# A change to a kernel

A Trainium2 kernel in Tile. Each change is traced through the code before it is run; then its result is given, and at the end why.

## The inputs

From the reference program:

~~~python
D_MODEL = 1024
BATCH = 1
SEQ = 256
DEPTH = 2
GRID_W = 64
CTX_LEN = 256
HEAD_DIM = 64
A_HEADS = 8
A_KV_HEADS = 2
B_HEADS = 8
NB_KH_MAX = 8
NB_KW = 16
C_HEADS = 16
C_KV_HEADS = 2
C_WINDOW = 128
Q_BLOCK = 128
D_FF = 2816
CONV_W = 3
ROPE_THETA = 10000.0
LN_EPS = 1e-5
RMS_EPS = 1e-6
NEG = -1e30
DN_ALPHA = (2 * DEPTH) ** 0.25
DN_BETA = (8 * DEPTH) ** -0.25
N_EVEN = (DEPTH + 1) // 2
N_ODD = DEPTH // 2
A_Q = A_HEADS * HEAD_DIM
A_KV = A_KV_HEADS * HEAD_DIM
B_W = B_HEADS * HEAD_DIM
EVEN_IN = A_Q + 2 * A_KV + 3 * B_W
EVEN_MIX = A_Q + B_W
C_Q = C_HEADS * HEAD_DIM
C_KV = C_KV_HEADS * HEAD_DIM
ODD_IN = C_Q + 2 * C_KV
ODD_MIX = C_Q
CHUNK = 64
EPS = 1e-6
MLA_HEADS = 6
MLA_Q_RANK = 256
MLA_KV_RANK = 128
MLA_NOPE = 64
MLA_ROPE = 32
MLA_V = 64
DIFF_HEADS = 6
DIFF_QK = 32
DIFF_V = 2 * DIFF_QK
CH_HEADS = 4
CH_HD = 64
CH_LEFT = 8
CH_BAND = (CH_LEFT + 1) * CHUNK
REL_MAX = 256
N_REL = REL_MAX + CHUNK
MLA_WIDTH = MLA_HEADS * MLA_V
DIFF_WIDTH = DIFF_HEADS * DIFF_V
def setup_inputs(seed=0):
    out = dict(first_inputs(seed))
    for name, value in second_inputs(seed + 1).items():
        if name != "x":
            out[name + "_2"] = value
    return out
def setup_inputs(seed=0):
    import zlib
    import numpy as np
    out = dict(_drawn_inputs(seed))
    spreads = {}
    factors = {'ev_q_gain': 8.0,
     'ev_k_gain': 8.0,
     'ev_rpb': 8.0,
     'od_sink': 8.0,
     'ffn_conv_b': 6.391,
     'attn_norm_2': 4.201,
     'mla_q_norm_2': 8.0,
     'mla_kv_norm_2': 6.359,
     'diff_norm_2': 32.078,
     'mla_out_norm_2': 23.999,
     'chunk_out_norm_2': 26.579,
     'ffn_norm_2': 7.429,
     'ffn_conv_b_2': 6.984,
     'final_norm_2': 26.992}
    for name, (base, spread) in spreads.items():
        noise = np.random.default_rng([zlib.crc32(name.encode()), seed]).standard_normal(out[name].shape)
        drawn = base * np.exp(spread * noise) if base else spread * noise
        out[name] = __import__('jax').numpy.asarray(drawn.astype(out[name].dtype))
    for name, factor in factors.items():
        out[name] = (out[name] * factor).astype(out[name].dtype)
    return out
~~~

## The kernel

This version passes the check below. Parts that the changes do not touch are left out, as marked.

~~~python
import math
from contextlib import ExitStack
import numpy as np
import concourse.bass as bass
import concourse.tile as tile
from concourse import mybir
from concourse._compat import with_exitstack
F32 = mybir.dt.float32
F32R = mybir.dt.float32r
I32 = mybir.dt.int32
AF = mybir.ActivationFunctionType
ALU = mybir.AluOpType
AX = mybir.AxisListType
P = 128
DM = 1024
KC = 8
DFF = 2816
NFF = 22
ALPHA = 4.0 ** 0.25
# ... lines 20 to 23 left out
    half = 32
# ... lines 25 to 32 left out
    first = np.zeros((128, 416), np.float32)
# ... lines 34 to 53 left out
def kernel_body(ctx: ExitStack, tc: tile.TileContext, I, out, dbg=None):
    nc = tc.nc
    dbg = dbg or {}
    const = ctx.enter_context(tc.tile_pool(name="const", bufs=1))
    stream = ctx.enter_context(tc.tile_pool(name="stream", bufs=1))
    stat = ctx.enter_context(tc.tile_pool(name="stat", bufs=1))
    uid = [0]
    def nm(s):
        uid[0] += 1
        return f"{s}{uid[0]}"
    nwork = {}
    work_pool = [None, None]
    def work_phase(**bufs):
        if work_pool[0] is not None:
            work_pool[0].close()
        nwork.clear()
        nwork.update(bufs)
        work_pool[0] = ExitStack()
        work_pool[1] = work_pool[0].enter_context(tc.tile_pool(name=nm("work"), bufs=1, reuse_waits="tile"))
    def wtile(tag, shape, dt):
        return work_pool[1].tile([P] + list(shape), dt, tag=tag, bufs=nwork[tag], name=nm(tag))
    nbank = {}
    bank_pool = [None, None]
    def psum_phase(**bufs):
# ... lines 78 to 82 left out
        bank_pool[1] = bank_pool[0].enter_context(tc.tile_pool(
            name=nm("psum"), bufs=1, space=bass.MemoryType.PSUM, reuse_waits="tile"))
    ctx.callback(lambda: [p[0].close() for p in (work_pool, bank_pool) if p[0]])
    def bt(shape, dt=F32):
        return wtile("b", shape, dt)
    def mt(shape, dt=F32):
        return wtile("m", shape, dt)
    def sm(shape, dt=F32):
        return wtile("s", shape, dt)
    def at(shape, dt=F32R):
        return stream.tile([P] + list(shape), dt, tag="a", bufs=8, name=nm("a"))
    def xt():
        return stream.tile([P, DM], F32, tag="x", bufs=4, name=nm("x"))
    def st(n):
        return stat.tile([P, n], F32, tag="st", bufs=36, name=nm("st"))
    def pt(tag="t"):
        tag = "acc" if tag == "s" and nbank.get("s") == 0 else tag
        return bank_pool[1].tile([P, 512], F32, tag=tag, bufs=nbank[tag], name=nm("ps_" + tag))
    def attention_banks():
        psum_phase(acc=4, s=0, t=3, o=1)
    def ffn_banks():
        psum_phase(acc=4, t=4)
# ... lines 105 to 111 stand in the diff
        return ct(shape, dt, name, const1)
    DVE, ACT = mybir.EngineType.DVE, mybir.EngineType.Activation
    def ordered(*engines):
        return tc.manual_schedule(engines=set(engines))
    turn = [0]
    def ev(o, i, act=1, dve=1):
        turn[0] += 1
        if turn[0] % (act + dve) < act:
            nc.scalar.copy(o, i)
        else:
            nc.vector.tensor_copy(o, i)
    def TT(o, a, b, op, e=None):
        (e or nc.vector).tensor_tensor(o, a, b, op=op)
    def STT(o, a, s, b, op0, op1):
        nc.vector.scalar_tensor_tensor(o, a, s, b, op0=op0, op1=op1)
    def f(x):
        return x.bitcast(F32)
    def wraw(src, r0, nr, c0, w):
# ... lines 130 to 141 stand in the diff
            self.T, self.npk = T, 512 // T
            self.tiles = [at([self.npk, 2, T]) for _ in range((nkc + self.npk - 1) // self.npk)]
        def hi(self, kc, sl=slice(None)):
            return self.tiles[kc // self.npk][:, kc % self.npk, 0, sl]
        def lo(self, kc, sl=slice(None)):
            return self.tiles[kc // self.npk][:, kc % self.npk, 1, sl]
    def tok(t):
        return slice(t * P, (t + 1) * P)
    def prod_tok(act, nkc, src, c0, w, toks, use):
        per = max(1, min(nkc, 1024 // w))
        while nkc % per:
            per -= 1
        toks = list(toks)
        wts = {}
        for t0 in range(0, len(toks), 2):
            tt = toks[t0:t0 + 2]
            ps = {t: pt("acc") for t in tt}
            for k0 in range(0, nkc, per):
                if t0 == 0:
                    wts[k0] = wload(src, k0 * P, per, c0, w)
                hi, lo = wts[k0]
                prod_part(act, nkc, ps, k0, per, hi, lo, w)
            for t in tt:
                use(t, ps[t])
# ... lines 166 to 183 left out
    perm64 = kfirst[:, 256:384]
    selcol = kfirst[:, 384:416]
    def rsqrt(o, v):
        n = v.shape[-1]
        nc.gpsimd.tensor_tensor(o, v, nhalf if n == 1 else nhalf.to_broadcast([P, n]), op=ALU.pow)
    def tr(o, i, n=P):
        nc.tensor.transpose(o, i, ident[:n, :n])
# ... lines 191 to 196 left out
        src = I["x"] if t < 2 else I["ctx"]
        nc.gpsimd.dma_start(x, src[0, (t % 2) * P:(t % 2 + 1) * P, :])
        xin.append(x)
    cTw = c1([KC, 64], F32, "cTw")
# ... lines 201 to 217 left out
        p_ = pt()
# ... lines 219 to 222 left out
    adab = c1([96], F32, "adab")
    cols(adab, [r128(I["ada_b"], "l (k p) -> (l k) p")], 96)
    lncol = c1([64], F32, "lncol")
# ... lines 226 to 228 left out
    gates = c1([DM], F32, "gates")
    nc.gpsimd.memset(gates, 0.0)
    for l in range(2):
        for gi, kind in enumerate((2, 5)):
            r = 2 * (2 * l + gi)
            nc.gpsimd.dma_start(
                gates[r:r + 2, :], I["ada_b"][l:l + 1, kind * DM:(kind + 1) * DM].to_broadcast([2, DM]))
# ... lines 236 to 269 stand in the diff
        nc.vector.tensor_copy(sel, selcol[:, r:r + 1].to_broadcast([P, P]))
        g = bt([DM])
        for half in range(2):
            p_ = pt()
            nc.tensor.matmul(p_, sel, gates[:, half * 512:half * 512 + 512], start=True, stop=True)
            ev(g[:, half * 512:half * 512 + 512], p_)
        return g
    GB = c1([3, 2, 8, 2], F32, "GB")
    def make_gb(idx, lnrow, l, ks, kb):
        g_, b_ = lngc[:, lnrow, :], lnbc[:, lnrow, :]
        gb = g_.unsqueeze(2).to_broadcast([P, 8, 2])
        bb = b_.unsqueeze(2).to_broadcast([P, 8, 2])
        s1, sh = mcol[:, l, ks], mcol[:, l, kb]
        TT(GB[:, idx, 0], s1, gb, ALU.mult)
        TT(GB[:, idx, 1], s1, bb, ALU.mult)
        TT(GB[:, idx, 1], GB[:, idx, 1], sh, ALU.add)
    def to_actT(dst, pairs, affine, t0=0):
        def split(k2, tf):
            sl = slice(t0, t0 + 256)
            if dst.npk == 2:
                nc.scalar.copy(dst.tiles[k2][:, :, 0, :], tf)
                TT(dst.tiles[k2][:, :, 1, :], tf, f(dst.tiles[k2][:, :, 0, :]), ALU.subtract)
            else:
                for kk in range(2):
                    kc = 2 * k2 + kk
                    nc.scalar.copy(dst.hi(kc, sl), tf[:, kk])
                    TT(dst.lo(kc, sl), tf[:, kk], f(dst.hi(kc, sl)), ALU.subtract)
        last = None
        with ordered(DVE, ACT):
            for k2 in range(4):
                p_ = pt()
                pv = p_.rearrange("p (k t) -> p k t", k=2)
                for kk in range(2):
                    for i, x in enumerate(pairs):
                        kc = 2 * k2 + kk
                        tr(pv[:, kk, i * P:(i + 1) * P], x[:, kc * P:(kc + 1) * P])
                tf = sm([2, 256])
                for kk in range(2):
                    m, a = affine(2 * k2 + kk)
                    if kk == 0:
                        if a is None:
                            nc.scalar.mul(tf[:, kk], pv[:, kk], m)
                        else:
                            nc.scalar.activation(tf[:, kk], pv[:, kk], AF.Identity, bias=a, scale=m)
                    else:
                        if a is None:
                            nc.vector.tensor_scalar(tf[:, kk], pv[:, kk], m, None, op0=ALU.mult)
                        else:
                            nc.vector.tensor_scalar(tf[:, kk], pv[:, kk], m, a, op0=ALU.mult, op1=ALU.add)
                if last:
# ... lines 320 to 328 stand in the diff
                ada_chunk(*fillers.pop(0))
    xT = ActT(8, 512)
    for w in range(2):
        to_actT(xT, xin[2 * w:2 * w + 2],
                lambda kc, w=w: (mcol[:, 0, 1, kc, w:w + 1], mcol[:, 0, 0, kc, w:w + 1]), t0=256 * w)
    maskB = c1([256], F32, "maskB")
    nc.gpsimd.dma_start(maskB, I["k_once"][:, 0:256])
    maskW = c1([2, 256], F32R, "maskW")
    cm = ct([384], F32R, "cm")
    for dst, o, w in ((maskW.rearrange("p b k -> p (b k)"), 256, 512), (cm, 768, 384)):
        r_ = sm([w])
        nc.gpsimd.dma_start(r_, I["k_once"][:, o:o + w])
# ... lines 341 to 346 stand in the diff
        nc.scalar.mul(hi, src, scale)
        STT(lo, src, scale, f(hi), ALU.mult, ALU.subtract)
    def k_split(nh, src, scale):
        d, lo = sm([nh, 128], F32R), sm([nh * 64], F32R)
        nc.scalar.mul(d.rearrange("p h (a d) -> p h a d", a=2), src.unsqueeze(2).to_broadcast([P, nh, 2, 64]), scale)
        STT(lo.rearrange("p (h d) -> p h d", d=64), src, scale, f(d[:, :, 0:64]), ALU.mult, ALU.subtract)
        return d, lo
    def k_transposed(src, nh, kk_dst, klo_dst, scale=1.0):
        d, lo = k_split(nh, src, scale)
        p_ = pt()
        for i in range(nh):
            tr(p_[:, i * P:(i + 1) * P], f(d[:, i, :]))
        pv = p_.rearrange("p (h q) -> p h q", q=P)
        for dst, a, b in kk_dst:
            ev(dst, pv[:, a:b, :])
        p_ = pt()
        for i in range(nh // 2):
            tr(p_[:, i * P:(i + 1) * P], f(lo[:, i * P:(i + 1) * P]))
        ev(klo_dst, p_[:, 0:nh // 2 * P].rearrange("p (h q) -> p h q", q=P))
    def transposes(pd, nk, heads_n):
# ... lines 367 to 369 left out
        for h0 in range(0, heads_n, per):
            hs = list(range(h0, min(heads_n, h0 + per)))
# ... lines 372 to 382 left out
    def pv_pair(ops, col, pts, vs):
        nkb = pts[0].shape[1]
        for kb in range(nkb):
            for s in range(2):
                nc.tensor.matmul(ops[64 * s:64 * s + 64, col:col + P], vs(s, kb), pts[s][:, kb, :],
                                 start=(kb == 0), stop=(kb == nkb - 1))
    def o_to_tok(ops, npair, rs, dst):
        w = npair * P
        u = sm([512])
        ev(u[:, :w], ops[:, :w])
        p_ = pt()
        for i in range(npair):
# ... lines 395 to 412 stand in the diff
    nc.gpsimd.tensor_copy(g10[:, 9, :], g10[:, 8, :])
    def rope(dst, src, nh, t, alloc):
        c = cosT[:, t, :].unsqueeze(1).to_broadcast([P, nh, 64])
        tmp = alloc([nh, 64])
        sv = src.rearrange("p h (a b i) -> p h a b i", a=2, b=2)
        tv = tmp.rearrange("p h (a b i) -> p h a b i", a=2, b=2)
        sn = sinT[:, t, :].rearrange("p (a b i) -> p a b i", a=2, b=2)
        for b in range(2):
            TT(tv[:, :, :, b, :], sv[:, :, :, 1 - b, :],
               sn[:, :, b, :].unsqueeze(1).to_broadcast([P, nh, 2, 16]), ALU.mult, nc.gpsimd if b else nc.vector)
        TT(dst, src, c, ALU.mult)
        TT(dst, dst, tmp, ALU.add)
    W = I["ev_w_in"][0]
    vA = sm([4, 128])
# ... lines 427 to 472 stand in the diff
        rsum = st(2 * n)
# ... lines 474 to 491 stand in the diff
            for i in range(nh):
                j = (i % 2) * per + i // 2
                o = 2 * i0 + i
                nc.scalar.activation(pd[:, i, :], view(i), AF.Exp, bias=nmx[:, j:j + 1], accum_out=rsum[:, o:o + 1])
            pts = transposes(pd, nk, nh)
            for ip in range(per):
                pv_pair(ops, (i0 + ip) * P, pts[2 * ip:2 * ip + 2],
# ... lines 499 to 571 stand in the diff
        return g
    def ln_token(halves, xres, gate):
        tt = bt([DM])
        stats = stat.tile([P, 2, 6], F32, tag="bn", bufs=4, name=nm("bn"))
        for hh in range(2):
            sl = slice(hh * 512, hh * 512 + 512)
            TT(tt[:, sl], halves[hh], gate[:, sl], ALU.mult)
            STT(tt[:, sl], xres[:, sl], ALPHA, tt[:, sl], ALU.mult, ALU.add)
            nc.vector.bn_stats(stats[:, hh, :], tt[:, sl])
        mv = st(2)
        nc.vector.bn_aggr(mv, stats)
        ve = st(1)
        nc.vector.tensor_scalar(ve, mv[:, 1:2], 1e-5, None, op0=ALU.add)
        rs = st(1)
        rsqrt(rs, ve)
        nmr = st(1)
        STT(nmr, mv[:, 0:1], -1.0, rs, ALU.mult, ALU.mult)
        nc.scalar.activation(tt, tt, AF.Identity, bias=nmr, scale=rs)
        return tt
    def ln_res(xh, lg, lb, e=None):
        r = xt()
        e = e or nc.gpsimd
        e.tensor_tensor(r, xh, lg, op=ALU.mult)
        e.tensor_tensor(r, r, lb, op=ALU.add)
        return r
    taps = ct([4, 176], F32, "taps")
    for li, (cw, cb, l) in enumerate((("ffn_conv_w", "ffn_conv_b", 0), ("ffn_conv_w", "ffn_conv_b", 1),
                                      ("ffn_conv_w_2", "ffn_conv_b_2", 0), ("ffn_conv_w_2", "ffn_conv_b_2", 1))):
        wr = r128(I[cw][l], "j (k p) -> (j k) p")
        cols(taps[:, li, 0:128], [wr[0:128, :]], 128)
        cols(taps[:, li, 128:176], [wr[128:132, :], r128(I[cb][l:l + 1], "o (k p) -> (o k) p")], 48)
    def ffn_up(li, T, act, wup, s, causal):
        nseg = T // 256
        npk = 512 // T
        tp = taps[:, li]
        accs = {}
        for nme, base in (("a", 0), ("g", DFF)):
# ... lines 609 to 614 left out
            acc = [sm([512]) for _ in range(2)] if T == 512 else [sm([512])]
            accs[nme] = acc
            for fb in range(2):
                for sg in range(nseg):
                    sl = slice(sg * 256, sg * 256 + 256)
                    for kc in range(8):
                        hi, lo = wt[kc // 4]
# ... lines 622 to 648 left out
    def ffn(li, T, act, wup, wdn, causal, before_last=None, last=None):
# ... lines 650 to 676 left out
        hs = {}
# ... lines 678 to 696 left out
        def down_last(use):
            f0, f1 = parts[-1]
            wts = {(hf, f2): wload(wdn, f2 * P, 2, hf * 512, 512) for hf in range(2) for f2 in range(f0, f1, 2)}
            for pair in ((2, 3), (0, 1)):
                acc = {(t, hf): pt("acc") for t in pair for hf in range(2)}
                for (t, hf), o in acc.items():
                    for ff in range(f0, f1):
                        hi, lo = wts[hf, f0 + (ff - f0) // 2 * 2]
                        k, h = (ff - f0) % 2, hs[ff]
                        nc.tensor.matmul(o, h(0, t), hi[:, k, :], start=(ff == f0), stop=False)
                        nc.tensor.matmul(o, h(0, t), lo[:, k, :], start=False, stop=False)
                        nc.tensor.matmul(o, h(1, t), hi[:, k, :], start=False, stop=(ff == f1 - 1))
                use(pair, acc)
        for ip, (f0, f1) in enumerate(parts):
            for s in range(f0 // 2, f1 // 2):
                hs[2 * s], hs[2 * s + 1] = ffn_up(li, T, act, wup, s, causal)
            if ip == len(parts) - 1:
                down_last(lambda pair, acc: last(ysb, pair, acc))
                break
            down_part(ip)
            for f0_ in range(f0, f1):
                hs.pop(f0_)
# ... lines 719 to 737 stand in the diff
        nc.vector.bn_aggr(mv, bn)
        ve = st(1)
        nc.vector.tensor_scalar(ve, mv[:, 1:2], 1e-5, None, op0=ALU.add)
        rs = st(1)
        rsqrt(rs, ve)
        nmr = st(1)
# ... lines 744 to 761 stand in the diff
    ffn_banks()
    work_phase(wr=4, wh=5, wl=5, b=15, s=8)
    g5 = [bcast_gate(0, 1, w) for w in range(2)]
    x2in = xT
    xT = ActT(8, 512)
    x2 = []
    bns = [stat.tile([P, 2, 6], F32, tag="bn", bufs=4, name=nm("bn")) for _ in range(4)]
    def residual(ysb):
        for t in (2, 3, 0, 1):
            nc.gpsimd.tensor_tensor(ysb[t], ysb[t], g5[t // 2], op=ALU.mult)
            STT(ysb[t], x1[t], ALPHA, ysb[t], ALU.mult, ALU.add)
    def norm_pair(ysb, pair, acc):
        w = pair[0] // 2
        with ordered(DVE):
            for t in pair:
                for hf in range(2):
                    sl = slice(hf * 512, hf * 512 + 512)
# ... lines 779 to 783 left out
        to_actT(xT, [ysb[t] for t in pair],
                lambda kc: (GB[:, 1, 0, kc, w:w + 1], GB[:, 1, 1, kc, w:w + 1]), t0=256 * w)
        if w == 0:
            lg, lb = bcrow(I["ln_g"][0, 1:2, :]), bcrow(I["ln_b"][0, 1:2, :])
# ... lines 788 to 793 left out
    work_phase(wr=4, wh=5, wl=5, b=12, s=9)
# ... lines 795 to 797 left out
    W = I["od_w_in"][0]
    vv = sm([4, 128])
    kk1 = bt([2, 512], F32R)
    klo1 = sm([512], F32R)
    def use_kv(t, p_):
        e1 = sm([2, 64])
        nc.scalar.copy(e1, p_[:, 0:128].rearrange("p (h d) -> p h d", d=64))
        ev(vv[:, t, :], p_[:, 128:256])
        if t < 2:
            r = sm([2, 64])
            rope(r, e1, 2, t, sm)
            e1 = r
        k_transposed(e1, 2, [(kk1[:, :, tok(t)], 0, 2)], klo1[:, tok(t)].unsqueeze(1))
# ... lines 811 to 817 stand in the diff
        qg.append(qs)
        def use(t, p_):
            e1 = sm([8, 64])
            nc.scalar.copy(e1, p_.rearrange("p (h d) -> p h d", d=64))
            r = sm([8, 64])
            rope(r, e1, 8, t, sm)
            sq_ = bt([8, 128], F32R)
            stack_split(sq_, r, 8, 0.125, g == 0)
            for h0 in (0, 4):
                p2 = pt()
# ... lines 828 to 833 left out
    for g in range(2):
        qs = qg[g]
        hs = 64 * g
        for qb in range(2):
            ops = pt("o")
            rsum = st(8)
            for ip in range(4):
                pd = bt([2, 512])
# ... lines 842 to 851 left out
                TT(mx, mx, sk, ALU.max)
                nc.vector.tensor_scalar(nmx, mx, -1.0, None, op0=ALU.mult)
                for s in range(2):
                    nc.scalar.activation(pd[:, s, :], views[s], AF.Exp, bias=nmx[:, s:s + 1],
                                         accum_out=rsum[:, 2 * ip + s:2 * ip + s + 1])
                es = st(2)
                TT(es, sk, nmx, ALU.add)
                nc.scalar.activation(es, es, AF.Exp)
                TT(rsum[:, 2 * ip:2 * ip + 2], rsum[:, 2 * ip:2 * ip + 2], es, ALU.add)
                pts = transposes(pd, 512, 2)
# ... lines 862 to 876 stand in the diff
    for t in range(2):
        ln_finish(tts[t], bns[t])
        x1.append(ln_res(tts[t], lg, lb))
    to_actT(xT, tts, lambda kc: (GB[:, 2, 0, kc, 0:1], GB[:, 2, 1, kc, 0:1]))
    b2 = cl([54], F32, "b2")
# ... lines 882 to 902 left out
    c1 = 6.28125
# ... lines 904 to 937 left out
    for l in range(2):
        STT(nlam[:, l:l + 1], le[:, 2 * l + 1:2 * l + 2], -LI[l], le[:, 2 * l:2 * l + 1], ALU.add, ALU.subtract)
    GB2 = cl([2, 8], F32, "GB2")
    TT(GB2[:, 0], lngc[:, 3, :], b2[:, 0:8], ALU.mult)
    TT(GB2[:, 1], lnbc[:, 3, :], b2[:, 0:8], ALU.mult)
    ffn_banks()
    acc = ffn(1, 256, xT, I["ffn_w_up"][1], I["ffn_w_down"][1], False)
    g5 = bcast_gate(1, 1, 0)
    lg, lb = bcrow(I["ln_g"][1, 1:2, :]), bcrow(I["ln_b"][1, 1:2, :])
    x, xhat = [], []
    with ordered(DVE):
        for t in range(2):
# ... lines 950 to 956 stand in the diff
    to_actT(xT, xhat, lambda kc: (GB2[:, 0, kc:kc + 1], GB2[:, 1, kc:kc + 1]))
    for t in range(2):
        x.append(ln_res(xhat[t], lg, lb, nc.vector if t else nc.gpsimd))
    attention_banks()
    if "x3" in dbg:
        for t in range(2):
            nc.sync.dma_start(dbg["x3"][t], x[t])
    work_pool[0].close()
    work_pool[0] = None
    first.close()
    work_phase(wr=4, wh=5, wl=5, b=13, m=5, s=6)
    def rms_stat(src_list, width):
        n = len(src_list)
        ss = st(n)
# ... lines 971 to 973 left out
        v_ = st(n)
        nc.vector.tensor_scalar(v_, ss, 1.0 / width, 1e-6, op0=ALU.mult, op1=ALU.add)
        rs = st(n)
        rsqrt(rs, v_)
        return rs
    def rms_tok(x_):
        rs = rms_stat([x_], DM)
        o = bt([DM])
        nc.vector.tensor_scalar(o, x_, rs, None, op0=ALU.mult)
# ... lines 983 to 986 left out
        W = I["w_in_2"][l]
# ... lines 988 to 1041 left out
            def hi(self, kc, sl=slice(None)):
                return cqT.hi(2, sl)
            def lo(self, kc, sl=slice(None)):
                return cqT.lo(2, sl)
# ... lines 1046 to 1048 left out
        for half in range(2):
# ... lines 1050 to 1053 left out
        for half in range(2):
# ... lines 1055 to 1069 left out
        for srcs, dst in ((qf, qm), (kf, km)):
# ... lines 1071 to 1081 left out
        for which, dst in ((0, qd), (1, kd)):
# ... lines 1083 to 1121 left out
        ytok = [xt() for _ in range(2)]
# ... lines 1123 to 1222 left out
        for qb in range(2):
            attend_mc(qb, "m", 3, 1)
        project_c()
        for qb in range(2):
            attend_diff(qb)
        for qb in range(2):
# ... lines 1229 to 1232 left out
        yT = ActT(8, 256)
# ... lines 1234 to 1243 left out
        for hf in range(2):
# ... lines 1245 to 1247 left out
        xT = ActT(8, 256)
# ... lines 1249 to 1251 left out
        acc = ffn(2 + l, 256, xT, I["w_ffn_in_2"][l], I["w_ffn_out_2"][l], True)
# ... lines 1253 to 1263 left out
        rs = rms_stat([x[t]], DM)
# ... lines 1265 to 1280 left out
def build(nc, arrays, dbg=None):
    I = {n: nc.dram_tensor(f"in_{n}", a.shape, mybir.dt.from_np(a.dtype), kind="ExternalInput").ap()
# ... lines 1283 to 1295 left out
~~~

## The check

Each version is built for the chip and then run in the instruction-level simulator with its race detector on. The run must end, and the outputs must be finite and agree with the reference within bounds. A version can fail by a data race, a semaphore race, a deadlock, NaN or inf, wrong values, a read of memory that it has not written, or a refusal by the build. The simulator fills memory that was never written with NaN and refuses most reads of bytes that still belong to an earlier tile. Tile gives a tile its slot at its first write; tiles of one tag take their slots in the order in which the code first writes them, while other ready work may be reordered; a deadlock over slots is found when the kernel is built.

## Change 1, to the kernel above

~~~diff
--- before.py
+++ after.py
@@ -105,7 +105,7 @@
     first = ExitStack()
     const1 = first.enter_context(tc.tile_pool(name="const1", bufs=1))
     attention_banks()
-    work_phase(wr=3, wh=4, wl=4, b=15, m=6, s=8)
+    work_phase(wr=2, wa=2, wh=4, wl=4, bb=2, bh=2, pd=2, b=12, s=7, xr=2)
     def ct(shape, dt=F32, name="c", pool=None):
         return (pool or const).tile([P] + list(shape), dt, name=name, tag=name)
     def c1(shape, dt=F32, name="c"):
@@ -130,12 +130,14 @@
         raw = wtile("wr", [nr, w], F32)
         nc.sync.dma_start(raw, src[r0:r0 + P * nr, c0:c0 + w].rearrange("(k p) f -> p k f", p=P))
         return raw
+    nload = [0]
     def wload(src, r0, nr, c0, w):
         raw = wraw(src, r0, nr, c0, w)
         hi = wtile("wh", [nr, w], F32R)
         lo = wtile("wl", [nr, w], F32R)
         nc.scalar.copy(hi, raw)
-        TT(lo, raw, f(hi), ALU.subtract)
+        nload[0] += 1
+        TT(lo, raw, f(hi), ALU.subtract, nc.gpsimd if nload[0] % 4 == 0 else None)
         return hi, lo
     class ActT:
         def __init__(self, nkc, T):
@@ -236,34 +238,37 @@
     mcol = c1([2, 4, 8, 2], F32, "mcol")
     KIND = {0: 0, 1: 1, 3: 2, 4: 3}
     def ada_chunk(l, n):
-        kind, half = n // 2, n % 2
+        kind, quarter = n // 4, n % 4
         gi = 2 * l + (0 if kind == 2 else 1) if kind in (2, 5) else 0
         sh = 32 - 2 * gi
+        raws = []
+        for q in range(2):
+            raw = wtile("wa" if "wa" in nwork else "wr", [4, 256], F32)
+            nc.sync.dma_start(raw, I["ada_w"][l, q * 512:q * 512 + 512, n * 256:n * 256 + 256]
+                              .rearrange("(k p) f -> p k f", p=P))
+            raws.append(raw)
         p_ = pt("acc")
-        for q in range(4):
-            raw = wraw(I["ada_w"][l], q * 256, 2, n * 512, 512)
-            for kk in range(2):
-                kc = 2 * q + kk
-                j = kc % 4
-                nc.tensor.matmul(p_[32 * j:32 * j + 32, :], cTw[:, kc, sh:sh + 32], raw[:, kk, :],
-                                 start=(kc < 4), stop=(kc >= 4))
+        for q in range(2):
+            for j in range(4):
+                nc.tensor.matmul(p_[32 * j:32 * j + 32, 0:256], cTw[:, 4 * q + j, sh:sh + 32], raws[q][:, j, :],
+                                 start=(q == 0), stop=(q == 1))
         if kind in (2, 5):
-            g = gates[:, half * 512:half * 512 + 512]
-            TT(g, p_, g, ALU.add)
+            g = gates[:, quarter * 256:quarter * 256 + 256]
+            TT(g, p_[:, 0:256], g, ALU.add)
             return
-        a = sm([512])
-        nc.scalar.copy(a, p_)
+        a = sm([256])
+        nc.scalar.copy(a, p_[:, 0:256])
         p2 = pt()
-        for i in range(4):
+        for i in range(2):
             tr(p2[:, i * P:(i + 1) * P], a[:, i * P:(i + 1) * P])
-        red = st(8)
+        red = st(4)
         nc.vector.tensor_reduce(
             red.rearrange("p (f c) -> p f c", c=2),
-            p2.rearrange("p (f j c) -> p f c j", f=4, j=4)[:, :, 0:2, :], axis=AX.X, op=ALU.add)
-        b0 = 48 * l + kind * 8 + half * 4
-        STT(mcol[:, l, KIND[kind], half * 4:half * 4 + 4, :], red.rearrange("p (f c) -> p f c", c=2),
+            p2[:, 0:256].rearrange("p (f j c) -> p f c j", f=2, j=4)[:, :, 0:2, :], axis=AX.X, op=ALU.add)
+        b0 = 48 * l + kind * 8 + quarter * 2
+        STT(mcol[:, l, KIND[kind], quarter * 2:quarter * 2 + 2, :], red.rearrange("p (f c) -> p f c", c=2),
             1.0 if kind in (1, 4) else 0.0,
-            adab[:, b0:b0 + 4].unsqueeze(2).to_broadcast([P, 4, 2]), ALU.add, ALU.add)
+            adab[:, b0:b0 + 2].unsqueeze(2).to_broadcast([P, 2, 2]), ALU.add, ALU.add)
     def bcast_gate(l, gi, who):
         r = 2 * (2 * l + gi) + who
         sel = sm([P])
@@ -320,9 +325,10 @@
                     split(*last)
                 last = (k2, tf)
             split(*last)
-    for n in range(4):
-        ada_chunk(0, n)
-    fillers = [(0, n) for n in (4, 5, 6, 7, 8, 9, 10, 11)] + [(1, n) for n in range(12)]
+    for quarter in range(4):
+        for kind in range(2):
+            ada_chunk(0, 4 * kind + quarter)
+    fillers = [(0, n) for n in range(8, 24)] + [(1, n) for n in range(24)]
     def filler(n=1):
         for _ in range(n):
             if fillers:
@@ -341,6 +347,8 @@
         nc.scalar.copy(dst, r_)
     ident_r = ct([P], F32R, "ident_r")
     nc.scalar.copy(ident_r, ident)
+    perm64_r = c1([P], F32R, "perm64_r")
+    nc.scalar.copy(perm64_r, perm64)
     def stack_split(stage, src, nh, scale, hi_first):
         o = 0 if hi_first else 64
         hi, lo = stage[:, :, o:o + 64], stage[:, :, 64 - o:128 - o]
@@ -395,18 +403,28 @@
             tr(p_[:, i * P:(i + 1) * P], u[:, i * P:(i + 1) * P])
         TT(dst.rearrange("p (h d) -> p h d", d=64), p_[:, :w].rearrange("p (h d) -> p h d", d=64),
            rs.unsqueeze(2).to_broadcast([P, 2 * npair, 64]), ALU.mult)
-    def o_to_actT(dst, srcs, T):
-        for t, src in enumerate(srcs):
-            for k4 in range(2):
-                p_ = pt()
-                for i in range(4):
-                    tr(p_[:, i * P:(i + 1) * P], src[:, (k4 * 4 + i) * P:(k4 * 4 + i + 1) * P])
-                for i in range(4):
-                    kc = k4 * 4 + i
-                    v = p_[:, i * P:(i + 1) * P]
-                    nc.scalar.copy(dst.hi(kc, tok(t)), v)
-                    TT(dst.lo(kc, tok(t)), v, f(dst.hi(kc, tok(t))), ALU.subtract)
-    g10 = mt([10, 64])
+    class HeadsT:
+        def __init__(self, nt, halves):
+            self.tiles = {(t, hf): new() for t in range(nt) for hf, new in enumerate(halves)}
+        def half(self, t, hf):
+            return self.tiles[t, hf].rearrange("p (k a t) -> p k a t", k=4, a=2)
+        def hi(self, kc, sl):
+            return self.half(sl.start // P, kc // 4)[:, kc % 4, 0, :]
+        def lo(self, kc, sl):
+            return self.half(sl.start // P, kc // 4)[:, kc % 4, 1, :]
+    def o_norm(ops, npair, rs, dst):
+        w = npair * P
+        r = sm([w])
+        nc.vector.tensor_copy(r.rearrange("p (h d) -> p h d", d=64), rs.unsqueeze(2).to_broadcast([P, 2 * npair, 64]))
+        p_ = pt()
+        for i in range(npair):
+            tr(p_[:, i * P:(i + 1) * P], r[:, i * P:(i + 1) * P])
+        u, v = sm([w]), sm([npair, P])
+        nc.scalar.copy(u, p_[:, :w])
+        TT(v, ops[:, :w].rearrange("p (k t) -> p k t", t=P), u.rearrange("p (k t) -> p k t", t=P), ALU.mult)
+        nc.scalar.copy(dst[:, :, 0, :], v)
+        TT(dst[:, :, 1, :], v, f(dst[:, :, 0, :]), ALU.subtract)
+    g10 = c1([10, 64], F32, "g10")
     nc.gpsimd.dma_start(g10[:, 0, :], I["ev_q_gain"].to_broadcast([P, 64]))
     nc.gpsimd.dma_start(g10[:, 8, :], I["ev_k_gain"].to_broadcast([P, 64]))
     nc.gpsimd.tensor_copy(g10[:, 1:8, :], g10[:, 0:1, :].to_broadcast([P, 7, 64]))
@@ -427,46 +445,52 @@
     qA = {(w, g): bt([4, 256], F32R) for w in (1, 0) for g in range(2)}
     kkA = bt([2, 512], F32R)
     kloA = sm([512], F32R)
-    e1s = {}
+    def norm_rope(t, h0, nh, p_):
+        e1 = sm([nh, 64])
+        ev(e1, p_[:, 0:nh * 64].rearrange("p (h d) -> p h d", d=64))
+        sq = sm([nh, 64])
+        nc.scalar.square(sq, e1)
+        ss = st(nh)
+        nc.vector.tensor_reduce(ss, sq, axis=AX.X, op=ALU.add)
+        v_ = st(nh)
+        nc.vector.tensor_scalar(v_, ss, 1.0 / 64, 1e-6, op0=ALU.mult, op1=ALU.add)
+        rs = st(nh)
+        rsqrt(rs, v_)
+        nc.gpsimd.tensor_tensor(e1, e1, g10[:, h0:h0 + nh], op=ALU.mult)
+        TT(e1, e1, rs.unsqueeze(2).to_broadcast([P, nh, 64]), ALU.mult)
+        if t < 2:
+            qn = sm([nh, 64])
+            rope(qn, e1, nh, t, sm)
+            return qn
+        return e1
+    def q_stage(t, qn, heads_):
+        n = len(heads_)
+        sq_ = wtile("pd", [n, 128], F32R)
+        for i0, i1, first in ((0, sum(h < 4 for h, _ in heads_), True), (sum(h < 4 for h, _ in heads_), n, False)):
+            if i0 == i1:
+                continue
+            stack_split(sq_[:, i0:i1], qn[:, i0:i1], i1 - i0, 0.125, first)
+            p_ = pt()
+            for i in range(i0, i1):
+                tr(p_[:, (i - i0) * P:(i - i0 + 1) * P], f(sq_[:, i, :]))
+            a = heads_[i0][0] % 4
+            ev(qA[t // 2, 0 if first else 1][:, a:a + i1 - i0, tok(t % 2)],
+               p_[:, 0:(i1 - i0) * P].rearrange("p (h q) -> p h q", q=P))
     def use_a0(t, p_):
-        e1s[t] = mt([10, 64])
-        ev(e1s[t][:, 0:6, :], p_[:, 0:384].rearrange("p (h d) -> p h d", d=64))
+        qn = norm_rope(t, 0, 6, p_)
+        q_stage(t, qn, [(h, h) for h in range(6)])
     def use_a1(t, p_):
-        ev(e1s[t][:, 6:10, :], p_[:, 0:256].rearrange("p (h d) -> p h d", d=64))
         ev(vA[:, t, :], p_[:, 256:384])
-        stage_a(t, e1s.pop(t))
-    def stage_a(t, e1):
-        sq = mt([10, 64])
-        nc.scalar.square(sq, e1)
-        ss = st(10)
-        nc.vector.tensor_reduce(ss, sq, axis=AX.X, op=ALU.add)
-        v_ = st(10)
-        nc.vector.tensor_scalar(v_, ss, 1.0 / 64, 1e-6, op0=ALU.mult, op1=ALU.add)
-        rs = st(10)
-        rsqrt(rs, v_)
-        nc.gpsimd.tensor_tensor(e1, e1, g10, op=ALU.mult)
-        TT(e1, e1, rs.unsqueeze(2).to_broadcast([P, 10, 64]), ALU.mult)
-        qn = e1
-        if t < 2:
-            qn = mt([10, 64])
-            rope(qn, e1, 10, t, mt)
-        sq_ = bt([8, 128], F32R)
-        stack_split(sq_[:, 0:4], qn[:, 0:4], 4, 0.125, True)
-        stack_split(sq_[:, 4:8], qn[:, 4:8], 4, 0.125, False)
-        for h0 in (0, 4):
-            p_ = pt()
-            for i in range(4):
-                tr(p_[:, i * P:(i + 1) * P], f(sq_[:, h0 + i, :]))
-            ev(qA[t // 2, h0 // 4][:, :, tok(t % 2)], p_.rearrange("p (h q) -> p h q", h=4))
-        k_transposed(qn[:, 8:10], 2, [(kkA[:, :, tok(t)], 0, 2)], kloA[:, tok(t)].unsqueeze(1))
+        qn = norm_rope(t, 6, 4, p_)
+        q_stage(t, qn, [(6, 0), (7, 1)])
+        k_transposed(qn[:, 2:4], 2, [(kkA[:, :, tok(t)], 0, 2)], kloA[:, tok(t)].unsqueeze(1))
     prod_tok(xT, 8, W, 0, 384, (2, 3, 0, 1), use_a0)
     filler()
     prod_tok(xT, 8, W, 384, 384, (2, 3, 0, 1), use_a1)
     filler()
-    ytok = [xt() for _ in range(4)]
-    def attn_l0(qb, pairs, q_of, kk_of, klo_of, v_of, dst, bias=None):
-        lat = qb < 2
-        nk, k0 = (512, 0) if lat else (256, 256)
+    yT = HeadsT(4, [lambda: stream.tile([P, DM], F32R, tag="x", bufs=4, name=nm("y")), lambda: at([DM])])
+    def attn_l0(qb, pairs, score, v_of, dst):
+        nk, k0 = (512, 0) if qb < 2 else (256, 256)
         per = 512 // nk
         n = len(pairs)
         ops = pt("o")
@@ -474,18 +498,12 @@
         for i0 in range(0, n, per):
             hs_ = [h for pr in pairs[i0:i0 + per] for h in pr]
             nh = len(hs_)
-            pd = bt([nh, nk])
+            pd = wtile("pd", [nh, nk], F32)
             nmx = st(nh)
             banks = [pt("s"), pt("s")]
             view = lambda i: banks[i % 2][:, (i // 2) * nk:(i // 2) * nk + nk]
             for i, h in enumerate(hs_):
-                q, hs = q_of(h)
-                v = view(i)
-                nc.tensor.matmul(v, q, kk_of(h)[:, k0:k0 + nk], start=True, stop=False)
-                nc.tensor.matmul(v, q[hs:hs + 64], klo_of(h)[hs:hs + 64, k0:k0 + nk],
-                                 start=False, stop=(bias is None or not lat))
-                if bias is not None and lat:
-                    nc.tensor.matmul(v[:, 0:256], perm64, bias(h), start=False, stop=True)
+                score(h, view(i), slice(k0, k0 + nk))
             for i in range(2):
                 nc.vector.tensor_reduce(nmx[:, i * per:(i + 1) * per], banks[i].rearrange("p (h k) -> p h k", h=per),
                                         axis=AX.X, op=ALU.max, negate=True)
@@ -499,73 +517,73 @@
                         lambda s, kb: v_of(hs_[2 * ip + s], k0 // P + kb))
         rs = st(2 * n)
         nc.vector.reciprocal(rs, rsum)
-        o_to_tok(ops, n, rs, dst)
+        o_norm(ops, n, rs, dst)
     def project_b(g):
-        qs, ks = {w: bt([4, 256], F32R) for w in (1, 0)}, [bt([2, 512], F32R) for _ in range(2)]
-        kl = bt([2, 512], F32R)
+        qk = []
+        for kind in range(2):
+            wts = [wload(W, k * 512, 4, 768 + 512 * kind + 256 * g, 256) for k in range(2)]
+            for pr in range(2):
+                p_ = pt("acc")
+                for kc in range(8):
+                    hi, lo = (w[:, kc % 4, pr * P:(pr + 1) * P] for w in wts[kc // 4])
+                    nc.tensor.matmul(p_, hi, xT.hi(kc), start=(kc == 0), stop=False)
+                    nc.tensor.matmul(p_, hi, xT.lo(kc), start=False, stop=False)
+                    nc.tensor.matmul(p_, lo, xT.hi(kc), start=False, stop=(kc == 7))
+                d = bt([2, 512], F32R)
+                sc = 1.0 if kind else 0.125
+                nc.scalar.mul(d[:, 0, :], p_, sc)
+                STT(d[:, 1, :], p_, sc, f(d[:, 0, :]), ALU.mult, ALU.subtract)
+                qk.append(d)
         v = bt([4, 256])
-        def use_q(t, p_):
-            src = p_[:, 0:256].rearrange("p (h d) -> p h d", d=64)
-            stg = sm([4, 128], F32R)
-            sv = stg.rearrange("p (a b) x -> p a b x", b=2)
-            s4 = src.rearrange("p (a b) d -> p a b d", b=2)
-            stack_split(sv[:, :, 0], s4[:, :, 0], 2, 0.125, True)
-            stack_split(sv[:, :, 1], s4[:, :, 1], 2, 0.125, False)
-            p2 = pt()
-            for i in range(4):
-                tr(p2[:, i * P:(i + 1) * P], f(stg[:, i, :]))
-            ev(qs[t // 2][:, :, tok(t % 2)], p2.rearrange("p (h q) -> p h q", h=4))
-        def use_k(t, p_):
-            k_transposed(p_[:, 0:256].rearrange("p (h d) -> p h d", d=64), 4,
-                         [(ks[i][:, :, tok(t)], 2 * i, 2 * i + 2) for i in range(2)], kl[:, :, tok(t)])
-        def use_v(t, p_):
-            ev(v[:, t, :], p_[:, 0:256])
-        for kind, use in ((0, use_q), (1, use_k), (2, use_v)):
-            prod_tok(xT, 8, W, 768 + 512 * kind + 256 * g, 256, (2, 3, 0, 1), use)
-            filler()
-        return qs, ks, kl, v
-    def attend_b(g, qs, ks, kl, v, fill):
-        for qb in (2, 3, 0, 1):
-            bb = None
-            if qb < 2:
-                bb = bt([4, 256])
-                for ql in range(2):
-                    for h in range(4):
-                        qr = 2 * qb + ql
-                        base = I["ev_rpb"][0, 4 * g + h]
-                        src = bass.AP(base.tensor, base.offset + (7 - qr) * 31 - 48, [[1, 64], [31, 4], [1, 64]])
-                        nc.gpsimd.dma_start(
-                            bb[64 * ql:64 * ql + 64, h, :].rearrange("p (a b) -> p a b", a=4), src)
-                nc.gpsimd.tensor_tensor(bb, bb, maskB.unsqueeze(1).to_broadcast([P, 4, 256]), op=ALU.add)
-            attn_l0(qb, [(0, 1), (2, 3)],
-                    lambda h: (qs[qb // 2][:, h, tok(qb % 2)], 64 * (h % 2)),
-                    lambda h: ks[h // 2][:, h % 2, :],
-                    lambda h: kl[:, h // 2, :],
-                    lambda h, kb: v[:, kb, h * 64:h * 64 + 64],
-                    ytok[qb][:, 512 + 256 * g:768 + 256 * g],
-                    bias=(lambda h: bb[:, h, :]) if bb is not None else None)
-            filler(fill)
+        prod_tok(xT, 8, W, 1792 + 256 * g, 256, (2, 3, 0, 1), lambda t, p_: ev(v[:, t, :], p_[:, 0:256]))
+        return qk[0:2], qk[2:4], v
+    def load_bias(g, qb, pr):
+        bb = wtile("bb", [2, 256], F32)
+        for ql in range(2):
+            for h in range(2):
+                base = I["ev_rpb"][0, 4 * g + 2 * pr + h]
+                src = bass.AP(base.tensor, base.offset + (7 - 2 * qb - ql) * 31 - 48, [[1, 64], [31, 4], [1, 64]])
+                nc.gpsimd.dma_start(bb[64 * ql:64 * ql + 64, h, :].rearrange("p (a b) -> p a b", a=4), src)
+        nc.gpsimd.tensor_tensor(bb, bb, maskB.unsqueeze(1).to_broadcast([P, 2, 256]), op=ALU.add)
+        d = wtile("bh", [2, 2, 256], F32R)
+        nc.scalar.copy(d[:, 0], bb)
+        nc.gpsimd.tensor_tensor(d[:, 1], bb, f(d[:, 0]), op=ALU.subtract)
+        return d
+    def attend_a(qb):
+        def score(h, o, ks):
+            q, hs, k = qA[qb // 2, h // 4][:, h % 4, tok(qb % 2)], 64 * (h // 4), h // 4
+            nc.tensor.matmul(o, q, kkA[:, k, ks], start=True, stop=False)
+            nc.tensor.matmul(o, q[hs:hs + 64], kloA[hs:hs + 64, ks], start=False, stop=True)
+        attn_l0(qb, [(0, 1), (2, 3), (4, 5), (6, 7)], score,
+                lambda h, kb: vA[:, kb, (h // 4) * 64:(h // 4) * 64 + 64], yT.half(qb, 0))
+    def attend_b(qb, g, qs, ks_, v):
+        bias = {pr: load_bias(g, qb, pr) for pr in range(2)} if qb < 2 else None
+        def score(h, o, ks):
+            pr, hs = h // 2, 64 * (h % 2)
+            q, k = qs[pr][hs:hs + 64, :, tok(qb)], ks_[pr][hs:hs + 64, :, ks]
+            nc.tensor.matmul(o, q[:, 0, :], k[:, 0, :], start=True, stop=False)
+            nc.tensor.matmul(o, q[:, 0, :], k[:, 1, :], start=False, stop=False)
+            nc.tensor.matmul(o, q[:, 1, :], k[:, 0, :], start=False, stop=bias is None)
+            if bias:
+                nc.tensor.matmul(o[:, 0:256], perm64_r, bias[pr][:, 0, h % 2, :], start=False, stop=False)
+                nc.tensor.matmul(o[:, 0:256], perm64_r, bias[pr][:, 1, h % 2, :], start=False, stop=True)
+        attn_l0(qb, [(0, 1), (2, 3)], score, lambda h, kb: v[:, kb, h * 64:h * 64 + 64],
+                yT.half(qb, 1)[:, 2 * g:2 * g + 2])
     b0 = project_b(0)
-    for qb in (2, 3, 0, 1):
-        attn_l0(qb, [(0, 1), (2, 3), (4, 5), (6, 7)],
-                lambda h: (qA[qb // 2, h // 4][:, h % 4, tok(qb % 2)], 64 * (h // 4)),
-                lambda h: kkA[:, h // 4, :],
-                lambda h: kloA,
-                lambda h, kb: vA[:, kb, (h // 4) * 64:(h // 4) * 64 + 64],
-                ytok[qb][:, 0:512])
-        filler(1)
-    attend_b(0, *b0, 1)
+    filler(4)
+    for qb in (2, 3):
+        attend_a(qb)
     b1 = project_b(1)
-    attend_b(1, *b1, 1)
-    filler(99)
+    filler(8)
+    for qb in (0, 1):
+        attend_a(qb)
+    for g, b in ((0, b0), (1, b1)):
+        for qb in (2, 3):
+            attend_b(qb, g, *b)
+    for g, b in ((0, b0), (1, b1)):
+        for qb in (0, 1):
+            attend_b(qb, g, *b)
     make_gb(0, 0, 0, 3, 2)
-    make_gb(1, 1, 1, 1, 0)
-    make_gb(2, 2, 1, 3, 2)
-    if "ytok" in dbg:
-        for t in range(4):
-            nc.sync.dma_start(dbg["ytok"][t], ytok[t])
-    yT = ActT(8, 512)
-    o_to_actT(yT, ytok, 512)
     def bcrow(a):
         g = bt([DM])
         nc.gpsimd.dma_start(g, a.to_broadcast([P, DM]))
@@ -719,19 +737,18 @@
             if ip == len(parts) - 2:
                 before_last(ysb)
     g2 = [bcast_gate(0, 0, w) for w in range(2)]
-    xres = []
-    for t in range(4):
-        x = bt([DM])
+    def x_half(t, hf):
+        x = wtile("xr", [512], F32)
         src = I["x"] if t < 2 else I["ctx"]
-        nc.gpsimd.dma_start(x, src[0, (t % 2) * P:(t % 2 + 1) * P, :])
-        xres.append(x)
+        nc.gpsimd.dma_start(x, src[0, (t % 2) * P:(t % 2 + 1) * P, hf * 512:hf * 512 + 512])
+        return x
     Wo = I["ev_w_out"][0]
     tts = [bt([DM]) for _ in range(4)]
     bns = [stat.tile([P, 2, 6], F32, tag="bn", bufs=4, name=nm("bn")) for _ in range(4)]
     def ln_half(tt, bn, src, hf, gate, x):
         sl = slice(hf * 512, hf * 512 + 512)
         TT(tt[:, sl], src, gate[:, sl], ALU.mult)
-        STT(tt[:, sl], x[:, sl], ALPHA, tt[:, sl], ALU.mult, ALU.add)
+        STT(tt[:, sl], x, ALPHA, tt[:, sl], ALU.mult, ALU.add)
         nc.vector.bn_stats(bn[:, hf, :], tt[:, sl])
     def ln_finish(tt, bn):
         mv = st(2)
@@ -744,18 +761,23 @@
         STT(nmr, mv[:, 0:1], -1.0, rs, ALU.mult, ALU.mult)
         nc.scalar.activation(tt[:, 0:512], tt[:, 0:512], AF.Identity, bias=nmr, scale=rs)
         nc.vector.tensor_scalar(tt[:, 512:1024], tt[:, 512:1024], rs, nmr, op0=ALU.mult, op1=ALU.add)
-    for hf in range(2):
-        prod_tok(yT, 8, Wo, hf * 512, 512, range(4),
-                 lambda t, p_: ln_half(tts[t], bns[t], p_, hf, g2[t // 2], xres[t]))
+    xT = ActT(8, 512)
+    x1 = {}
+    for w in (1, 0):
+        pair = (2 * w, 2 * w + 1)
+        for hf in range(2):
+            prod_tok(yT, 8, Wo, hf * 512, 512, pair,
+                     lambda t, p_: ln_half(tts[t], bns[t], p_, hf, g2[t // 2], x_half(t, hf)))
+        for t in pair:
+            ln_finish(tts[t], bns[t])
+        to_actT(xT, [tts[t] for t in pair],
+                lambda kc: (GB[:, 0, 0, kc, w:w + 1], GB[:, 0, 1, kc, w:w + 1]), t0=256 * w)
+    filler(99)
+    make_gb(1, 1, 1, 1, 0)
+    make_gb(2, 2, 1, 3, 2)
     lg, lb = bcrow(I["ln_g"][0, 0:1, :]), bcrow(I["ln_b"][0, 0:1, :])
-    xT = ActT(8, 512)
-    x1 = []
-    for w in range(2):
-        for t in (2 * w, 2 * w + 1):
-            ln_finish(tts[t], bns[t])
-            x1.append(ln_res(tts[t], lg, lb))
-        to_actT(xT, tts[2 * w:2 * w + 2],
-                lambda kc, w=w: (GB[:, 0, 0, kc, w:w + 1], GB[:, 0, 1, kc, w:w + 1]), t0=256 * w)
+    for t in (2, 3, 0, 1):
+        x1[t] = ln_res(tts[t], lg, lb)
     if "x1" in dbg:
         for t in range(4):
             nc.sync.dma_start(dbg["x1"][t], x1[t])
@@ -811,7 +833,7 @@
     prod_tok(xT, 8, W, 1024, 256, (2, 3, 0, 1), use_kv)
     sinkb = c1([16], F32, "sinkb")
     nc.gpsimd.dma_start(sinkb, I["od_sink"].to_broadcast([P, 16]))
-    ytok = [bt([DM]) for _ in range(2)]
+    yT = HeadsT(2, [lambda: at([DM])] * 2)
     qg = []
     def project_q(g):
         qs = [bt([4, 256], F32R) for _ in range(2)]
@@ -862,15 +884,13 @@
                 pv_pair(ops, ip * P, pts, lambda s, kb: vv[:, kb, g * 64:g * 64 + 64])
             rs = st(8)
             nc.vector.reciprocal(rs, rsum)
-            o_to_tok(ops, 4, rs, ytok[qb][:, g * 512:g * 512 + 512])
-    yT = ActT(8, 256)
-    o_to_actT(yT, ytok, 256)
+            o_norm(ops, 4, rs, yT.half(qb, g))
     g2 = bcast_gate(1, 0, 0)
     tts = [bt([DM]) for _ in range(2)]
     bns = [stat.tile([P, 2, 6], F32, tag="bn", bufs=4, name=nm("bn")) for _ in range(2)]
     for hf in range(2):
         prod_tok(yT, 8, I["od_w_out"][0], hf * 512, 512, range(2),
-                 lambda t, p_: ln_half(tts[t], bns[t], p_, hf, g2, x2[t]))
+                 lambda t, p_: ln_half(tts[t], bns[t], p_, hf, g2, x2[t][:, hf * 512:hf * 512 + 512]))
     lg, lb = bcrow(I["ln_g"][1, 0:1, :]), bcrow(I["ln_b"][1, 0:1, :])
     xT = ActT(8, 256)
     x1 = []
@@ -950,7 +970,7 @@
             tt = bt([DM])
             bn = stat.tile([P, 2, 6], F32, tag="bn", bufs=4, name=nm("bn"))
             for hf in range(2):
-                ln_half(tt, bn, acc[t, hf], hf, g5, x1[t])
+                ln_half(tt, bn, acc[t, hf], hf, g5, x1[t][:, hf * 512:hf * 512 + 512])
             ln_finish(tt, bn)
             xhat.append(tt)
     xT = ActT(8, 256)
~~~

### Trace

1. Hunks in order.
- `work_phase`: wr 3→2, b 15→12, s 8→7, tag "m" dropped; new tags wa, bb, bh, pd, xr with 2 slots each.
- `wload`: every fourth `lo` subtract moves to GpSimd.
- `ada_chunk`: 256 columns, two `[4,256]` raw tiles, PSUM "acc" columns 0:256.
- First chunks 8 instead of 4; `fillers` has 16+24 entries.
- `perm64_r`: new F32R copy of `perm64`.
- `o_to_actT` replaced by `HeadsT` and `o_norm`; `g10` moves to `c1`.
- `stage_a` split into `norm_rope` and `q_stage` ("s", "pd").
- `yT` uses four "x" and four "a" tiles; `attn_l0` takes `score`.
- `project_b` projects q and k feature-major; `load_bias`, `attend_a`, `attend_b`; 14 filler calls precede `make_gb(0,...)`.
- `x_half` ("xr"); `ln_half` takes a half-width `x`.
- Output projection per pair; `filler(99)` and two `make_gb` move later.
- Layer 1 uses `HeadsT` and `o_norm`; two `ln_half` callers slice.

2. Tag "m". The printed `mt` users in this phase (`g10`, `e1s`, `sq`, `qn`, `rope(..., mt)`) are all removed, and the last phase declares `m=5`. Users in omitted lines cannot be seen.

3. SBUF. Slots of wr, wa, wh, wl, b, pd, bh are 4 KiB; s, xr, bb are 2 KiB; old m is 10·64·4 = 2560 B. Old: 26·4 + 15 + 16 = 135 KiB. New: (2+2+4+4+2+2+12)·4 + (2+7+2)·2 = 112 + 22 = 134 KiB. `const1` grows by 2.5 + 0.5 KiB, and it stays open through the 148 KiB phase (`wr=4, wh=5, wl=5, b=15, s=8` = 29·4 + 16 = 132 KiB; the 148 figure is wrong, 132 stands). Growth there is 3 KiB; the total cannot be formed because constant tiles are left out.

4. `ada_chunk`. kc = 4q+j reads rows 512q+128j, matching `raws[q][:, j, :]`. Each j writes its own quadrant with `start=(q == 0)`; the Trainium skill, "PSUM — Partial Sum Buffer", states that groups in different quadrants of a bank are independent. n=0: b0=0, mcol chunk 0:2. n=23, l=1: kind 5, gates columns 768:1024. Two transposes fill p2 0:256, which holds all that the reduce reads.

5. Does `make_gb(0, 0, 0, 3, 2)` read unwritten `mcol`? It needs kinds 4 and 3 of layer 0, n=12..19. Fillers before it: 1+1+4+8 = 14, n=8..21. Covered. `g2` needs kind 2, n=8..11, covered. Layer 1 and n=22,23 come in `filler(99)`, before `make_gb(1,...)` and `g5`. Later additions to `gates` touch rows 0..1 with zeros if the `cTw` window is zero elsewhere, as the `sh` shift implies; the `cTw` lines are left out.

6. `q_stage`. `use_a0`: heads 0..5, ranges (0,4,True) and (4,6,False), a=0 in both. `use_a1`: heads 6,7, range (0,0) skipped, (0,2,False), a=6%4=2. All four head rows of both `qA` groups get written. `g10[:, 6:10]` gives q gain for two heads and k gain for two, and `qn[:, 2:4]` is k. The loop name `first` is local to the function and leaves the ExitStack alone.

7. Tag "s", 7 slots. `vA` and `kloA` are held until `attend_a(1)`, leaving 5. `use_a1` for t<2: e1, sq (freed after the reduce), qn, tmp, then d, lo with e1 and tmp freed: at most four. `o_norm` holds r, u, v and `transposes` adds tiles in omitted lines.

8. Tag "b", 12 slots. `qA` 4 + `kkA` 1 + `project_b(0)` 5 = 10. `attend_a(2)` and `(3)` are the last readers of the two `qA[1,*]`, giving 8. `project_b(1)` then first-writes five tiles: four d and v, total 13. Is that one too many? The held ones are `qA[0,0]`, `qA[0,1]`, `kkA`, five of b0, four d of b1: 12. The thirteenth, v of b1, waits until `attend_a(0)` and `attend_a(1)` have read `qA[0,*]`, which the code writes later.

9. Can `attend_a(0)`, `(1)` finish while v waits? `prod_tok(xT, 8, W, 2048, 256, (2,3,0,1), ...)` first-writes two "acc" tiles for t=2,3 and two for t=0,1. Each is released only after `ev(v[:, t, :], ...)`, which needs the slot of v. That is four of `acc=4`. In `attn_l0`, `banks = [pt("s"), pt("s")]`, and `pt` maps "s" to "acc" under `s=0`. Tiles of one tag are first written in code order, so the score banks come after those four tiles and after the `filler(8)` banks, and no "acc" slot is free. The cycle: v needs a "b" slot; a slot needs `attend_a(1)` scores (or, for b0 tiles, `attend_b` scores); those need an "acc" slot; that needs v written. Even `qA[0,0]` is read by both qb=0 and qb=1 scores.

10. Recount of step 8. `kkA = bt([2, 512])` is read by `attend_a(0/1)`. `project_b`: `for kind in range(2)`, `for pr in range(2)`, each `d = bt([2, 512], F32R)`, four tiles, plus `v = bt([4, 256])`. All ten are read in `attend_b`, after both `attend_a`. 10 + 3 = 13 against `b=12`. The declarations `vA = sm`, `qA` and `kkA` are printed as context. Whether `transposes` also draws on "b" is left out; it could only add holders. The count stands.

11. Is the slot given at the first write with waiting possible elsewhere? Reordering of other ready work does not help, since step 9 shows all four PSUM "acc" slots pinned. The "t" and "o" banks are free but `score` does not use them.

12. Tag "a", 8 slots. `xT = ActT(8, 512)` has npk=1, eight tiles, all slots, read until the end of `project_b(1)`. `yT.half(qb, 1)` is first written in `attend_b`, after those reads. Matmul reads of xT complete even in the cycle above, so this is not a second cycle. Later the new xT needs eight with yT's four: pair w=1 frees two, leaving two held, so 2+8 = 10 exceeds 8. Chunks six and seven wait for `prod_tok` of w=0, which needs "acc", weights and "xr" but `to_actT` uses "t" and "s"; `ordered(DVE, ACT)` may block there. A possible second deadlock, met later.

13. Tag "x": `xin` four tiles are freed after the first two `to_actT` calls; four y tiles follow; `x1` comes after both projections. No excess.

14. `score` in `attend_b`: one group per view; with per=2 the second head's `start=True` comes after the first group ended. Operands start at partition hs on both sides. `project_b` outputs 512 columns, one bank. GpSimd operands in `wload` and `load_bias` are SBUF only.

15. `o_norm`: r transposed gives partition 64s+d the factor of head 2i+s per token, matching `pv_pair`'s layout. The multiply has one PSUM input, `ops`, with `u` in SBUF.

16. Weighing. Values and operands trace clean. Steps 8 to 10 give thirteen live "b" tiles for twelve slots, with the releasing scores blocked behind four held "acc" banks; this holds on every schedule. Step 12 is a possible further slot cycle of the same kind. Space at step 3 is unresolved but small. The forecast is a slot deadlock found at build.

Verdict before the run: it deadlocks (chance of passing: 17 in 100).

### Result

The version deadlocked.

~~~text
DeadlockException: Deadlock detected!
Tile xr710_3120 (needed by I-3121, InstDMACopy from kernel.py::743) is waiting for a slot of tag 'xr' of pool 'work2' (bufs=2); all of that tag's slots are held by xr694_3036, xr695_3041.
Tile bb586_2654 (needed by I-2655, InstDMACopy from kernel.py::546) is waiting for a slot of tag 'bb' of pool 'work2' (bufs=2); all of that tag's slots are held by bb559_2541, bb561_2550.
Tile bh560_2547 (needed by I-2548, InstTensorCopy from kernel.py::549) is waiting for a slot of tag 'bh' of pool 'work2' (bufs=2); all of that tag's slots are held by bh533_2434, bh535_2443.
Tile wa358_1753 (needed by I-1754, InstDMACopy from kernel.py::247) is waiting for a slot of tag 'wa' of pool 'work2' (bufs=2); all of that tag's slots are held by wa352_1732, wa353_1734.
Tile b341_1615 (needed by I-1678, InstTensorCopy from kernel.py::122) is waiting for a slot of tag 'b' of pool 'work2' (bufs=12); all of that tag's slots are held by b233_999, b235_1027, b243_1067, b245_1095, b246_1098, b328_1516, b330_1544, b338_1584, b340_1612, b92_418, b93_419, b94_420.
Tile ps_acc354_1736 (needed by I-1737, InstMatmult from kernel.py::253) is waiting for a slot of tag 'acc' of pool 'psum1' (bufs=4); all of that tag's slots are held by ps_acc342_1616, ps_acc343_1617, ps_acc350_1680, ps_acc351_1681.
Tile wh699_3050 (needed by I-3052, InstTensorCopy from kernel.py::138) is waiting for a slot of tag 'wh' of pool 'work2' (bufs=4); all of that tag's slots are held by wh683_2966, wh686_2984, wh689_3002, wh692_3020.
Tile wr704_3084 (needed by I-3085, InstDMACopy from kernel.py::131) is waiting for a slot of tag 'wr' of pool 'work2' (bufs=2); all of that tag's slots are held by wr698_3048, wr701_3066.
If the tiles on a line above must be live at the same time, raise bufs= for their tag or give some of them another tag.
  line 1313, in kernel: build(nc, arrays)
  line 1306, in build: with tile.TileContext(nc, schedule_with_timeline_sim=True) as tc:
~~~

## Trying a fix

Steps 8 to 10 found this: b341 is the thirteenth tile for `bufs=12`; b92 to b94 are `qA[0,*]` and `kkA`. Four "acc" banks, ps_acc342 to ps_acc351, await `v`. Running `attend_a(0)`, `attend_a(1)` first costs no space. Step 12's "a" overrun is mended likewise.

~~~diff
--- before.py
+++ after.py
@@ -574,8 +574,8 @@
     for qb in (2, 3):
         attend_a(qb)
-    b1 = project_b(1)
     filler(8)
     for qb in (0, 1):
         attend_a(qb)
+    b1 = project_b(1)
     for g, b in ((0, b0), (1, b1)):
         for qb in (2, 3):
@@ -771,4 +771,6 @@
         for t in pair:
             ln_finish(tts[t], bns[t])
+    for w in (1, 0):
+        pair = (2 * w, 2 * w + 1)
         to_actT(xT, [tts[t] for t in pair],
                 lambda kc: (GB[:, 0, 0, kc, w:w + 1], GB[:, 0, 1, kc, w:w + 1]), t0=256 * w)
~~~

After both `attend_a` calls `qA` and `kkA` can be released, so b0 and b1 hold ten "b" tiles of twelve. All `yT` reads now precede the new `xT` writes, so its eight "a" tiles find slots. Filler counts and pool sizes stay. The risk is the 3 KiB growth of `const1`, or "s" pressure from `transposes`, whose lines are left out. A pass is more likely than not. Chance of passing: 77 in 100.

The patched version passed the check.

The run confirms that the patched version builds and agrees with the reference; it was not run on a chip. The patch cures the slot cycle and keeps both fillers. It gives up starting `project_b(1)` before the last two `attend_a` calls, and, in the written order only, the first pair's `to_actT` before the second pair's projection. That second hunk was not tested alone, so its need is unproven and it may order too much. The risk named for "s" rested on left-out lines.

## Why change 1 failed

The check's rule decides the case: a tile gets its slot at its first write, and first writes of one tag follow code order. Score banks of `attend_a` therefore cannot pass the "acc" banks that the code writes earlier. Before the change, the four `attn_l0` calls that read `qA` and `kkA`, and `attend_b(0, ...)`, stood ahead of `project_b(1)`, and tag "b" had 15 slots, so the layer's early tiles could be released first.

On a chip. The build stops while the instructions are being ordered, so no program exists and nothing reaches a chip.

The trace in hindsight. Steps 8 and 9 decided it: thirteen tiles for twelve slots, with the scores behind four held "acc" banks. The message confirms both counts. Its holder list names no further "b" tile, so `transposes`, left open in step 10, adds no holder at the stop.

Step 10's reads hold: the q and k tiles are read by `score` and `v` through `pv_pair`, both under `attend_b`. Two slips did not touch the verdict. Step 1's "14 filler calls" are four calls that run 14 chunks before `make_gb(0,...)`, and step 3's "148 KiB" is 132 KiB, as that step itself corrects.

Step 12's second cycle on tag "a" does not appear in the message. The patched version moves both `to_actT` calls behind both projections, so its pass does not show whether the old order would have blocked; step 12 stays undecided. The pass does settle the space total left open in step 3, since the patch changes no pool size.

To carry over. When a change moves writers ahead of the readers that release earlier tiles, or cuts `bufs`, count the live tiles of each tag at every first write against its `bufs`. If one tile must wait, check whether the work that waits with it holds slots, here of PSUM, that the releasing readers need.
